# A change to a kernel

A Trainium2 kernel in Tile. Each change is traced through the code before it is run; then its result is given, and at the end why.

## The inputs

From the reference program:

~~~python
D_MODEL = 1024
BATCH = 1
SEQ = 1024
DEPTH = 2
GRID_W = 64
CTX_LEN = 256
N_FOURIER_GROUPS = 4
FOURIER_GROUP_DIM = D_MODEL // 8
FOURIER_WIDTH = N_FOURIER_GROUPS * FOURIER_GROUP_DIM
N_SGU_HEADS = 4
SGU_HEAD_DIM = D_MODEL // 8
SGU_WIDTH = N_SGU_HEADS * SGU_HEAD_DIM
CHUNK = 128
EVEN_IN_WIDTH = FOURIER_WIDTH + 2 * SGU_WIDTH
EVEN_OUT_WIDTH = FOURIER_WIDTH + SGU_WIDTH
NA_HEADS = 16
NA_HEAD_DIM = D_MODEL // NA_HEADS
WIN_H = 8
WIN_W = 16
D_FF = 2816
CONV_W = 3
N_MOD = 6
EPS = 1e-6
NEG_INF = -1e30
N_EVEN = (DEPTH + 1) // 2
N_ODD = DEPTH // 2
kernel_name = "hybrid_fourier_sgu_natten_dit"
_drawn_inputs = setup_inputs
def setup_inputs(seed: int = 0) -> dict:
    key = jax.random.key(seed)
    ks = jax.random.split(key, 24)
    nrm = jax.random.normal
    D = D_MODEL
    return {
        "x": nrm(ks[0], (BATCH, SEQ, D), jnp.float32),
        "c": nrm(ks[1], (BATCH, D), jnp.float32),
        "ctx": nrm(ks[2], (BATCH, CTX_LEN, D), jnp.float32),
        "c_ctx": nrm(ks[3], (D,), jnp.float32),
        "norm1_g": 1.0 + 0.1 * nrm(ks[4], (DEPTH, D), jnp.float32),
        "norm2_g": 1.0 + 0.1 * nrm(ks[5], (DEPTH, D), jnp.float32),
        "ada_w": 0.5 * D ** -0.5 * nrm(ks[6], (DEPTH, D, N_MOD * D), jnp.float32),
        "ada_b": 0.02 * nrm(ks[7], (DEPTH, N_MOD * D), jnp.float32),
        "even_w_in": D ** -0.5 * nrm(ks[8], (N_EVEN, D, EVEN_IN_WIDTH), jnp.float32),
        "even_w_s": CHUNK ** -0.5 * nrm(ks[9], (N_EVEN, N_SGU_HEADS, CHUNK, CHUNK), jnp.float32),
        "even_b_s": 1.0 + 0.1 * nrm(ks[10], (N_EVEN, N_SGU_HEADS, CHUNK), jnp.float32),
        "even_w_out": EVEN_OUT_WIDTH ** -0.5 * nrm(ks[11], (N_EVEN, EVEN_OUT_WIDTH, D), jnp.float32),
        "odd_w_qkv": D ** -0.5 * nrm(ks[12], (N_ODD, D, 3 * D), jnp.float32),
        "odd_q_g": 1.0 + 0.1 * nrm(ks[13], (N_ODD, NA_HEAD_DIM), jnp.float32),
        "odd_k_g": 1.0 + 0.1 * nrm(ks[14], (N_ODD, NA_HEAD_DIM), jnp.float32),
        "odd_rpb": 0.1 * nrm(ks[15], (N_ODD, NA_HEADS, 2 * WIN_H - 1, 2 * WIN_W - 1), jnp.float32),
        "odd_w_o": D ** -0.5 * nrm(ks[16], (N_ODD, D, D), jnp.float32),
        "ffn_w_up": D ** -0.5 * nrm(ks[17], (DEPTH, D, 2 * D_FF), jnp.float32),
        "ffn_conv_w": CONV_W ** -0.5 * nrm(ks[18], (DEPTH, CONV_W, D_FF), jnp.float32),
        "ffn_conv_b": 0.02 * nrm(ks[19], (DEPTH, D_FF), jnp.float32),
        "ffn_w_down": D_FF ** -0.5 * nrm(ks[20], (DEPTH, D_FF, D), jnp.float32),
    }
def setup_inputs(seed=0):
    import zlib
    import numpy as np
    out = dict(_drawn_inputs(seed))
    spreads = {}
    factors = {'ctx': 2.769,
     'even_b_s': 3.456,
     'odd_q_g': 8.0,
     'odd_k_g': 8.0,
     'odd_rpb': 29.066,
     'ffn_conv_b': 8.0}
    for name, (base, spread) in spreads.items():
        noise = np.random.default_rng([zlib.crc32(name.encode()), seed]).standard_normal(out[name].shape)
        drawn = base * np.exp(spread * noise) if base else spread * noise
        out[name] = __import__('jax').numpy.asarray(drawn.astype(out[name].dtype))
    for name, factor in factors.items():
        out[name] = (out[name] * factor).astype(out[name].dtype)
    return out
~~~

## The kernel

This version passes the check below. Parts that the changes do not touch are left out, as marked.

~~~python
import math
from contextlib import ExitStack
import concourse.bass as bass
import concourse.tile as tile
from concourse import mybir
from concourse.masks import make_identity
from concourse._compat import with_exitstack
F32 = mybir.dt.float32
F32R = mybir.dt.float32r
AF = mybir.ActivationFunctionType
ALU = mybir.AluOpType
PSUM = bass.MemoryType.PSUM
P = 128
D = 1024
KD = D // P
NL = 1024
NCX = 256
# ... lines 18 to 25 left out
ROWS = 16
CB = 8
PASSES = ((0, 0), (0, 1), (1, 0))
# ... lines 29 to 40 left out
class Squares:
    def __init__(self, net, pool):
        self.net, self.lasts, self.n = net, {}, 0
        self.acc = f32(net.t(pool, [P, 2, net.width // 2], "act", F32R, bufs=4)).rearrange("p a b -> p (a b)")
# ... lines 45 to 48 left out
    def add(self, k, b, x):
        self.n += 1
        self.lasts[b] = self.tmp[self.n % 2][:, :x.shape[1]]
        self.net.sq_add(k, self.cols(b), x, self.lasts[b])
    def get(self, b):
        return self.cols(b), self.lasts[b]
class Ffn:
# ... lines 56 to 67 left out
        self.net, self.nc, self.layer, self.xs, self.slabs, self.pool = net, net.nc, layer, xs, slabs, pool
        self.halves = HALVES[len(xs) - 1]
        self.w2 = net.width // 2
        self.acts, self.wds, self.raw, self.slots, self.hf = {}, {}, {}, {}, {}
# ... lines 72 to 74 left out
        self.sq = Squares(net, pool)
    def t(self, shape, tag, dtype=F32, bufs=None):
        return self.net.t(self.pool, shape, tag, dtype, bufs)
# ... lines 78 to 82 left out
        lo = i // 14 * h.step
        return self.slabs[i % 14][:, lo:lo + h.n]
    def begin(self):
# ... lines 86 to 89 left out
        first = {x: self.t([P, 2, 4, P], "wd", F32R, 4) for x in ("A00", "S1", "S4", "S2")}
# ... lines 91 to 96 left out
        self.first, self.busy = (self.up_weights(0, first), first), False
        for x in ("load0", "load1", "s", "A00", "S2", "S1", "S4", "A01", "S3"):
            self.first[0][x]()
    def scaled(self, s, i, k, o, r):
        nc, net = self.nc, self.net
        st, lo, n, c = self.halves[s].fresh[i]
# ... lines 103 to 105 left out
    def first_norm(self, i):
        st, lo, n, c = self.halves[0].fresh[i]
# ... lines 108 to 114 left out
        for i, (st, lo, n, c) in enumerate(self.halves[1].fresh):
# ... lines 116 to 126 left out
    def operands(self, s):
# ... lines 128 to 131 left out
        def split(op, j, x):
            net.split(self.part(s, op, j, 0), self.part(s, op, j, 1), x)
# ... lines 134 to 164 left out
    def up_weights(self, f, slots):
# ... lines 166 to 168 left out
        raw = {}
        def load(i):
            t = net.t(net.wpool, [P, KD, P], "wr", bufs=2)
            lo = i * DFF + f * P
            nc.sync.dma_start(t, up[:, lo:lo + P].rearrange("(k p) n -> p k n", p=P))
            raw[f"A{i}0"], raw[f"A{i}1"] = t[:, 0:4], t[:, 4:8]
# ... lines 175 to 177 left out
        def split(name):
            x = raw[name]
            net.split(slots[name][:, 0], slots[name][:, 1], x, nc.gpsimd if self.busy and name in self.POOL else None)
            if name == "A00":
                op(raw["A10"], x, raw["A10"], ALU.subtract)
                op(x, raw["S1"], x, ALU.subtract)
                raw["S3"], raw["S2"] = raw["A10"], x
            if name == "S1":
                op(x, raw["A01"], raw["S2"], ALU.subtract)
                raw["S4"] = x
# ... lines 188 to 190 left out
    def fetch(self, j):
        raw = self.t([P, 2, 512], "wrd")
        f, lo = j // 2 * 2, j % 2 * 512
        self.nc.sync.dma_start(raw, self.net.a["ffn_w_down"][self.layer][f * P:(f + 2) * P, lo:lo + 512]
                               .rearrange("(t p) n -> p t n", p=P))
        self.raw[j] = raw
    def down_weights(self, j):
        raw = self.raw.pop(j)
# ... lines 199 to 203 left out
    def up(self, s, f, hooks, downs, prep, beside):
# ... lines 205 to 227 left out
        cw, layer = net.convw[self.layer], self.layer
# ... lines 229 to 237 left out
        def add(o, x, y):
            nc.vector.tensor_tensor(o, x, y, ALU.add)
# ... lines 240 to 249 left out
        todo = [("P1", lambda: nc.scalar.activation(c00, x["P1"], AF.Copy)),
# ... lines 251 to 284 left out
    def down(self, s, j, d, blocks=None):
# ... lines 286 to 288 left out
        for lo, m in blocks or self.blocks(s):
            pd = net.t(net.ps, [P, 512], "pq")[:, :m]
            for i, f in enumerate(fs):
                for pi, (wp, sp) in enumerate(PASSES):
                    nc.tensor.matmul(pd, self.wds[j][i][:, wp, d % 4], self.acts[f][:, sp, lo:lo + m],
                                     start=(i == 0 and pi == 0), stop=(i == len(fs) - 1 and pi == 2))
            for st, t0, num, c in h.live:
                a, b = max(lo, c), min(lo + m, c + num)
                if a < b:
                    x = self.xs[st][d][:, t0 + a - c:t0 + b - c]
                    nc.vector.scalar_tensor_tensor(x, pd[:, a - lo:b - lo], net.mod[:, self.layer, st, 5, d:d + 1], x,
                                                   ALU.mult, ALU.add)
    def run(self, hooks, beside, early, done):
# ... lines 302 to 307 left out
        for s, norm in ((0, self.ahead()), (1, beside)):
            if s == 1:
                next(beside, None)
            for f in range(NF):
                self.up(s, f, hooks, [lambda d=d, j=f - 2: self.down(s, j, j % 2 * 4 + d) for d in range(4)]
                        if 2 <= f < NF - 1 else [], lambda: prep(f),
                        {i: lambda: next(norm, None) for i in self.BESIDE.get(f, ())})
                hooks = {}
            side = self.operands(1) if s == 0 else early()
            for d in range(4, KD):
                self.down(s, NF - 3, d)
                next(side, None)
            prep(NF)
            for b, block in enumerate(self.blocks(s) if s else [None]):
                for d in range(KD):
                    self.down(s, NF - 2 + d // 4, d, block and [block])
                    if s:
                        if d == 0:
                            for _ in side:
                                pass
                        done(d, b)
                    elif d % 3 == 0:
                        next(side, None)
            for _ in side:
                pass
class Net:
    def __init__(self, ctx, tc, a):
        self.ctx, self.tc, self.nc, self.a = ctx, tc, tc.nc, a
        self.uid = 0
    def nm(self, s):
        self.uid += 1
        return f"{s}_{self.uid}"
    def t(self, pool, shape, tag, dtype=F32, bufs=None):
        if bufs is None:
            bufs = self.psbufs.get(tag)
        kw = {} if bufs is None else {"bufs": bufs}
        return pool.tile(shape, dtype, tag=tag, name=self.nm(tag), **kw)
# ... lines 345 to 356 stand in the diff
        order = list(order)
        hooks = hooks or {}
        if by_block:
            for i, s in enumerate(srcs):
                some = [(w, outs[i:i + 1]) for w, outs in items if len(outs) > i]
                for it in [some] if not apart or i + 1 < len(srcs) else [[x] for x in some]:
                    self.proj(it, [s], order, hooks=hooks if i == 0 else None)
            return
        for ki, k in enumerate(order):
            for w, outs in items:
                for pi, (wp, sp) in enumerate(PASSES):
                    for s, o in zip(srcs, outs):
                        nc.tensor.matmul(o, w(wp, k), s(k, sp),
                                         start=(ki == 0 and pi == 0),
                                         stop=(ki == len(order) - 1 and pi == 2))
            if ki in hooks:
                hooks[ki]()
    def mm3(self, out, l, r, first=True, last=True):
        nc = self.nc
        for i, (a, b) in enumerate(PASSES):
            nc.tensor.matmul(out, l[a], r[b], start=(first and i == 0), stop=(last and i == 2))
    def columns(self, pool, name, parts):
# ... lines 379 to 381 left out
        for i, (ap, row, col) in enumerate(parts):
            (nc.sync if i % 2 == 0 else nc.scalar).dma_start(r[row:row + ap.shape[0], col:col + ap.shape[1]], ap)
            n = max(n, row + ap.shape[0])
        def rest():
            pt = self.t(self.ps, [P, 512], "pq")
            nc.tensor.transpose(pt[:, :n], r[:n, :], self.ident[:n, :n])
            c = self.t(self.cpool, [P, n], name)
            nc.vector.tensor_copy(c, pt[:, :n])
            return c
        return rest
    def setup(self, pool):
# ... lines 393 to 402 left out
        self.sT = self.t(self.apool, [P, KD, 32], "sT")
        nc.gpsimd.memset(self.sT, 0.0)
        self.ones = self.t(cp, [P, 1], "ones")
        nc.gpsimd.memset(self.ones, 1.0 / D)
        self.eps = self.t(cp, [P, 1], "eps")
        nc.gpsimd.memset(self.eps, EPS)
        self.mod = self.t(cp, [P, 2, 2, NMOD, KD], "mod")
        self.gs = self.t(cp, [P, 2, 2, 2, KD], "gs")
        def early():
            c = k1()
            nc.scalar.activation(self.sT[:, :, 0], c[:, 0:8], AF.Silu)
            nc.scalar.activation(self.sT[:, :, 1], c[:, 8:16], AF.Silu)
            self.n1g, self.n2g, self.convb = c[:, 16:32], c[:, 32:48], c[:, 48:92]
            self.adab = k2()
        def late():
            parts = [(a["ffn_conv_w"][0].rearrange("w (k p) -> (w k) p", p=P), 0, 0)]
            for i, g in enumerate(("odd_q_g", "odd_k_g")):
# ... lines 420 to 425 left out
            nc.vector.tensor_scalar(self.qg, c3[:, 66:67], -(HD ** -0.5), None, ALU.mult)
            blk = self.t(pool, [P, P], "rows", bufs=2)
            nc.gpsimd.memset(blk, 0.0)
            nc.gpsimd.memset(blk[0:HD, 0:HD], 1.0 / HD)
            nc.gpsimd.memset(blk[HD:P, HD:P], 1.0 / HD)
            self.blk = self.t(cp, [P, P], "blk", F32R)
            nc.vector.tensor_copy(self.blk, blk)
        return early, late
    def ada(self, layer, j, room):
# ... lines 435 to 444 stand in the diff
        nc.vector.tensor_copy(m, acc[:, 0:256])
        tr = self.t(self.ps, [P, 512], "pq")
        for b in range(2):
            nc.tensor.transpose(tr[:, b * P:(b + 1) * P], m[:, b * P:(b + 1) * P], self.ident)
        trv = tr[:, 0:256].rearrange("p (b q s) -> p s q b", b=2, q=4)
        bias = self.adab[:, layer * 48 + j * 8:layer * 48 + j * 8 + 8].rearrange("p (q b) -> p q b", b=2)
# ... lines 451 to 462 stand in the diff
        for i in range(n):
            nc.tensor.matmul(pm[:, i * P:(i + 1) * P], col[:, i:i + 1].broadcast_to([P, P]), self.ident,
                             start=True, stop=True)
        return pm[:, :n * P]
    def colsum(self, x):
        n = x.shape[1] // P
        pm = self.t(self.ps, [P, 512], "pq")
        for i in range(n):
            self.nc.tensor.matmul(pm[:, i:i + 1], x[:, i * P:(i + 1) * P], self.ones, start=True, stop=True)
        return pm[:, :n]
    def sq_add(self, k, acc, x, tmp):
        nc = self.nc
        nc.scalar.activation(acc if k == 0 else tmp, x, AF.Square)
        if 0 < k < KD - 1:
            nc.gpsimd.tensor_tensor(acc, acc, tmp, ALU.add)
    def presum(self, acc):
        pre = self.t(self.cpool, [P, 8], "pre", bufs=3)[:, :acc.shape[1] // P]
        self.nc.vector.tensor_copy(pre, self.colsum(acc))
        return pre
    def rstd_col(self, pre, last):
# ... lines 483 to 485 left out
        nc.vector.tensor_tensor(col, self.colsum(last), pre, ALU.add)
# ... lines 487 to 489 left out
    def spread_to(self, out, col):
        for i in range(0, col.shape[1], 4):
            n = min(4, col.shape[1] - i)
            pm = self.spread(col[:, i:i + n], n)
            self.nc.scalar.activation(out[:, i * P:i * P + pm.shape[1]], pm, AF.Copy)
    def finish(self, mats, srcs, order, update, ffn, acc, square):
        queue, cols, left = [], {}, []
        seq = (0, 2, 1) if len(srcs) == 3 else (0, 1)
        for b in seq:
            for e, w, outs in mats:
                self.proj([(w, [outs[b]])], [srcs[b]], order, hooks=queue.pop(0) if queue else None)
# ... lines 501 to 503 left out
            def sums(b=b):
                with self.tc.high_priority():
                    a, last = acc(b)
                    cols[b] = self.rstd_col(self.presum(a), last)
            def rest(b=b):
                with self.tc.high_priority():
                    self.spread_to(acc(b)[0], cols[b])
                ffn.first_norm(b // 2)
                if b == seq[-2]:
                    left.append(ffn.operands(0))
                    for _ in range(4):
                        next(left[0])
# ... lines 516 to 521 left out
    def norm_block(self, xs, r, hs, layer, n, s, scratch, pool=False):
# ... lines 523 to 545 left out
        for st, x, lo, n, c, ho in ((0, xl, 0, 512, 0, self.lat), (0, xl, 512, 512, 512, self.lat + 512),
                                    (1, xc, 0, NCX, NL, 0)):
# ... lines 548 to 552 left out
        tag, bufs = ("hs", 14) if i < 7 else ("hx", 2)
        return [self.t(self.hpool, [P, self.width], tag, F32R, bufs=bufs) for _ in range(2)]
    def xl(self):
# ... lines 556 to 558 left out
    def srcs(self, h, ctx):
        cols = [slice(self.lat + lo, self.lat + lo + 512) for lo in (0, 512)] + [slice(0, NCX)] * ctx
        return [lambda k, p, c=c: h[k][p][:, c] for c in cols]
    def even(self, h, ada, spill, ws, hooks, close):
# ... lines 563 to 565 left out
        srcs = self.srcs(h, True)
# ... lines 567 to 585 left out
        first = go(8, 9, ws=ws, hooks=hooks)
        ws = [self.weights(w_in[:, 10 * P:11 * P])]
        spill()
        with tc.tile_pool(name="sgu", bufs=1) as pool:
            def gelu_v(g, pl, pc):
# ... lines 591 to 593 left out
                def rest():
                    tl = self.t(self.ps, [P, NL], "ps")
                    tcx = self.t(self.ps, [P, 512], "pq")
                    for i in range(10):
                        o = tl[:, i * P:(i + 1) * P] if i < 8 else tcx[:, (i - 8) * P:(i - 7) * P]
                        nc.tensor.transpose(o, vt[:, i * P:(i + 1) * P], self.ident)
                    vl, vc = self.xl(), self.xc()
                    nc.scalar.activation(vl, tl, AF.Copy)
                    nc.vector.tensor_copy(vc, tcx[:, 0:NCX])
                    sq = self.t(pool, [P, NL + NCX], "vt", bufs=2)
                    nc.scalar.activation(sq[:, 0:NL], tl, AF.Square)
                    nc.scalar.activation(sq[:, NL:], tcx[:, 0:NCX], AF.Square)
                    nc.vector.tensor_reduce(ss[:, g, :], sq.rearrange("p (n c) -> p n c", c=P),
                                            mybir.AxisListType.X, ALU.add)
                    v.append((vl, vc))
# ... lines 609 to 615 left out
            def spatial():
                r3()
                for g in range(G):
                    raw = self.t(pool, [P, P], "ut", bufs=2)
# ... lines 620 to 691 left out
    def tables(self, pool):
        nc, a = self.nc, self.a
        def load(name, n, k):
            x = self.t(pool, [P, 2, k, n], name, F32R)
            nc.gpsimd.dma_start(x, a[name].rearrange("q (k p) n -> p q k n", p=P))
            return [[x[:, q, i] for q in range(2)] for i in range(k)]
# ... lines 698 to 704 left out
    def fourier(self, fl, fc, tables, pool):
# ... lines 706 to 710 left out
        streams = [(fl, NL, pl, tabs, altr, altc[:, 0:2], pm[:, 0:P], pm[:, 256:258]),
# ... lines 712 to 718 left out
        for f, L, ps, *_ in streams:
            half = L // 2
# ... lines 721 to 732 left out
        for (f, L, ps, tb, ar, ac, mid, _), es, e in zip(streams, eo, em):
            half = L // 2
# ... lines 735 to 749 left out
        for (f, L, ps, tb, ar, ac, _, end), st, ms in zip(streams, sts, mss):
            half = L // 2
            nt = half // P
            for i in range(2):
                for lt in range(nt):
                    self.mm3(ps[:, i], [st[i][:, q, lt * P:(lt + 1) * P] for q in range(2)],
                             [tb[lt][q][:, i * half:(i + 1) * half] for q in range(2)],
                             first=(lt == 0), last=(lt == nt - 1 and i == 1))
# ... lines 758 to 772 left out
    def headnorm(self, pk, n, g, pool):
        nc = self.nc
        sp = self.t(pool, [P, 2, n], f"hsp{n}", F32R, bufs=1)
# ... lines 776 to 779 left out
        def rest():
            pm = self.t(self.ps, [P, 512], "pq")[:, :n]
            for q in range(2):
                nc.tensor.matmul(pm, self.blk, sp[:, q], start=(q == 0), stop=(q == 1))
            nc.scalar.activation(r, pm, AF.Sqrt, bias=self.eps)
            nc.vector.reciprocal(r, r)
            nc.vector.scalar_tensor_tensor(r, pk, g, r, ALU.mult, ALU.mult)
            return r
# ... lines 788 to 798 left out
    def qkv(self, h, pool, ready, begun):
# ... lines 800 to 819 left out
        def vv(pr, pl, pc):
# ... lines 821 to 824 left out
            def rest():
                o = self.t(pool, [P, 2 * (NL + NCX)], "kvs", F32R, bufs=2)
                ts = [self.t(self.ps, [P, 512], tag) for tag in ("pq", "pq", "pq")]
                for i in range(10):
                    nc.tensor.transpose(ts[i // 4][:, i % 4 * P:(i % 4 + 1) * P], vt[:, i * P:(i + 1) * P], self.ident)
                for x, i0, nt in ((ts[0], 0, 4), (ts[1], 4, 4), (ts[2][:, 0:NCX], 8, 2)):
                    src = x.rearrange("p (i e c) -> p e i c", i=nt, e=2)
                    dst = [o.rearrange("p (e i q c) -> p e i q c", e=2, i=10, q=2)[:, :, i0:i0 + nt, q]
                           for q in range(2)]
                    nc.scalar.activation(dst[0], src, AF.Copy)
                    nc.vector.tensor_tensor(dst[1], src, f32(dst[0]), ALU.subtract)
                nc.sync.dma_start(self.vd[2 * pr:2 * pr + 2].rearrange("e p n -> p e n"),
                                  f32(o).rearrange("p (e n) -> p e n", e=2))
# ... lines 838 to 843 left out
        todo = []
        for pr in range(NPAIR):
            items, outs = [], []
            pc = None
            for which in range(3):
# ... lines 849 to 863 left out
                srcs = self.srcs(h, True)
# ... lines 865 to 871 left out
                todo = []
                for wh, pl, px in outs:
                    todo += qk(pr, wh, pl, px) if wh < 2 else vv(pr, pl, px)
                items, outs = [], []
            ready(pr)
        for f in todo:
            f()
    def bias_setup(self, pool):
# ... lines 880 to 882 left out
        for c0 in range(0, 8, 2):
            e = self.t(pool, [HEADS, 2, 31, 24], "rpe", bufs=1)
            nc.gpsimd.memset(e, 0.0)
            for c in range(2):
                nc.gpsimd.tensor_scalar(e[:, c, 8:23, :], r[:, :, 7 - c0 - c:31 - c0 - c], -1.0, None, ALU.mult)
# ... lines 888 to 890 left out
            yield
# ... lines 892 to 899 left out
    def att_load(self, hd):
        nc = self.nc
        pr, e = hd // 2, hd % 2
# ... lines 903 to 908 left out
        raw = self.t(self.att0, [P, ROWS, 3, 8], "braw")
        nc.sync.dma_start(raw.rearrange("p r k c -> p (r k c)"), self.bd[hd].rearrange("r c x -> (r c) x"))
# ... lines 911 to 914 left out
        for i in range(2):
            nc.sync.dma_start(f32(k[i * HD:(i + 1) * HD]), self.kd[pr, i, sl])
            nc.sync.dma_start(f32(q[i * HD:(i + 1) * HD]), self.qd[pr, 0, sl])
        nc.sync.dma_start(f32(ql), self.qd[pr, 1, sl])
        nc.sync.dma_start(f32(v).rearrange("p i s c -> p (i s c)"), self.vd[hd])
        b = self.bias[e]
        rk = raw.rearrange("p r k c -> p k r c")
        mi = self.mi.rearrange("p (k r c) -> p k r c", k=3, c=8)
        mr = self.mr.rearrange("p (r c) -> p r c", c=8).unsqueeze(1).broadcast_to([P, 2, ROWS, 8])
        for lo, n, k0, m in ((896, 2, 1, mr), (0, 3, 0, mi), (640, 2, 0, mr)):
# ... lines 925 to 931 stand in the diff
        oo, of, todo, wide, scaled, done, first_scores = [], [], [], [], [], [], []
        def keys(cb):
            loc = list(range(max(cb - 1, 0), min(cb + 2, CB)))
            return [8, 9] + loc if cb == CB - 1 else loc + [8, 9]
        def slots(cb):
            u = cb % 2
            ks = [cb + 1, cb - 1, cb] if u else [cb - 1, cb, cb + 1]
            return [k for k in ks if 0 <= k < CB] + [8, 9]
        def scores(hd, cb):
            if cb == 2 and hd + 1 < HEADS:
                tiles[hd + 1] = self.att_load(hd + 1)
            q, ql, k, v, b = tiles[hd]
            ks = keys(cb)
            s = self.t(self.ps, [P, NL], "st")
            c = slice(cb * P, (cb + 1) * P)
            if cb == CB - 1:
                runs = [(0, 8, 2), (256, cb - 1, 2)]
# ... lines 949 to 956 left out
            st[hd, cb] = s[:, runs[0][0]:runs[1][0] + runs[1][2] * P], b
            if cb % 2 == 0:
                first_scores[:] = [s]
        def biasmax(hd, cb):
            s, b = st[hd, cb]
            bo = 896 if cb == 0 else 384 if cb == CB - 1 else 0
            n = s.shape[1]
            t = self.t(pool, [P, 640], "t", bufs=4)
            m = self.t(pool, [P, 1], "m", bufs=4)
            nc.vector.tensor_tensor_reduce(out=t[:, :n], in0=s, in1=b[:, bo:bo + n], scale=1.0, scalar=3.0e38,
                                           op0=ALU.add, op1=ALU.min, accum_out=m)
            st[hd, cb] = t[:, :n], m
# ... lines 969 to 975 stand in the diff
            t, _ = st[hd, cb]
            j, u = cb // 2, cb % 2
            if u == 0:
                ph[hd, j] = self.t(pool, [P, 2, 5, 2, P], "ph", F32R, bufs=2), self.t(self.ps, [P, 512], "tx")
            tl, tx = self.t(self.ps, [P, 512], "tl"), ph[hd, j][1]
            for i, kt in enumerate(slots(cb)):
                src = t[:, keys(cb).index(kt) * P:(keys(cb).index(kt) + 1) * P]
                o = tl[:, i * P:(i + 1) * P] if kt < 8 else tx[:, (2 * (kt - 8) + u) * P:(2 * (kt - 8) + u + 1) * P]
                nc.tensor.transpose(o, src, self.ident)
            n = len(slots(cb)) - 2
            st[hd, cb] = tl[:, :n * P].rearrange("p (k q) -> p k q", q=P), ph[hd, j][0][:, :, 3 - n:3, u]
        def high(hd, cb):
            tl, v = st[hd, cb]
            nc.scalar.activation(v[:, 0], tl, AF.Copy)
        def low(hd, cb):
            tl, v = st.pop((hd, cb))
# ... lines 992 to 1001 left out
        def values(hd, j):
            p = ph.pop((hd, j))[0]
# ... lines 1004 to 1006 left out
            one = [(kt, u) for u, kt in ((0, 2 * j - 1), (1, 2 * j + 2)) if 0 <= kt < CB]
            for n, (kt, i) in enumerate(both[:3]):
                nc.tensor.matmul(po, v[:, kt], p[:, 0, i], start=(n == 0), stop=False)
            for kt, u in one:
# ... lines 1011 to 1016 left out
            st[hd, j, "o"] = po
        def upper(hd, j):
            po = st[hd, j, "o"]
            lo = self.t(pool, [P, 256], "low", bufs=1)
            nc.scalar.activation(lo[HD:P], po[HD:P], AF.Copy)
            st[hd, j, "o"] = po, lo
        def four(ap):
            return ap.rearrange("p (u r c) -> p u r c", u=2, c=8)
        def chunk(t, j):
            return t.rearrange("p (r cb c) -> p cb r c", cb=CB, c=8)[:, 2 * j:2 * j + 2]
        def add(hd, j):
            po, lo = st.pop((hd, j, "o"))
            pr, e = hd // 2, hd % 2
            if e == 0 and j == 0:
                oo.append(self.operand(pr))
                of.append(self.t(self.wpool, [P, NL], "wr", bufs=2))
            nc.vector.tensor_tensor(chunk(of[pr], j)[e * HD:(e + 1) * HD], four(po[0:HD]), four(lo[HD:P]), ALU.add)
            if e == 1:
                rc = self.t(pool, [P, 2, 2], "rc", bufs=4)
                nc.vector.reciprocal(rc, sums[pr][:, 2 * j:2 * j + 2])
                todo.append((pr, j, rc))
        def widen():
            pr, j, rc = todo.pop(0)
# ... lines 1040 to 1042 left out
            wide.append((pr, j, rb))
        def spread(s):
            pr, j, rb = wide.pop()
            for u in range(2):
                nc.tensor.transpose(s[:, 768 + u * P:768 + (u + 1) * P], rb[:, u], self.ident)
            scaled.append((pr, j, s))
        def scale():
            pr, j, s = scaled.pop()
            o = chunk(of[pr], j)
            nc.vector.tensor_tensor(o, o, four(s[:, 768:1024]), ALU.mult)
            done.append((pr, j))
        def split():
            pr, j = done.pop()
            o, h, l = (chunk(t[:, 0:NL], j) for t in (of[pr], oo[pr][0], oo[pr][1]))
            nc.scalar.activation(h, o, AF.Copy)
            nc.gpsimd.tensor_tensor(l, o, f32(h), ALU.subtract)
        order = (('S0', 0), ('w1', 3), ('H0', 1), ('L1', 4), ('R0', 0), ('F0', 2), ('T1', 1), ('E0', 1), ('F1', 2), ('A1', 4), ('T0', 0), ('c0', 2), ('S1', 0), ('X1', 2), ('V1', 3), ('M0', 0), ('w0', 2), ('c1', 2), ('E1', 1), ('Y1', 2))
        unit = dict(S=scores, T=biasmax, E=expo, F=flip, c=high, w=low)
        pair = dict(X=highx, Y=lowx, V=values, L=upper, A=add)
# ... lines 1062 to 1075 stand in the diff
                    elif f[0] == "H":
                        if done:
                            split()
                    elif 0 <= i - lag < n:
                        hd, j = pairs[i - lag]
                        if f[0] in unit:
# ... lines 1082 to 1093 stand in the diff
        dr = tc.dram_tile
        xd = dr([KD, P, NL + NCX], F32, name="xd")
        self.kd = dr([NPAIR, 2, P, NL + NCX], F32, name="kd")
        self.vd = dr([HEADS, P, 20 * HD], F32, name="vd")
        self.qd = dr([NPAIR, 2, P, NL], F32, name="qd")
        self.nd = [dr([KD, P, w // 2], F32, name=f"nd{i}") for i, w in enumerate(WIDTH)]
        self.bd = dr([HEADS, ROWS, 8, 384], F32, name="bd")
        T = NL + NCX
        pool = tc.tile_pool
        self.psbufs = {"ps": 2, "pq": 4}
        self.cpool = self.ctx.enter_context(pool(name="cpool", bufs=1))
        self.wpool = self.ctx.enter_context(pool(name="wpool", bufs=2))
        with tc.using_default_side("right"):
            self.xpool = self.ctx.enter_context(pool(name="xpool", bufs=8))
# ... lines 1108 to 1114 left out
        with tc.using_default_side("right"):
            self.apool = astack.enter_context(pool(name="ada", bufs=1))
        mstack = ExitStack()
        mp = mstack.enter_context(pool(name="mix", bufs=1))
        with pool(name="psa", bufs=2, space=PSUM) as self.ps:
            xl, xc = [self.xl() for _ in range(KD)], [self.xc() for _ in range(KD)]
            sstack = ExitStack()
            sp = sstack.enter_context(pool(name="start", bufs=1))
            early, late = self.setup(mp)
            def load(src, pool, tag, q, bufs=None):
                t = self.t(pool, [P, D], tag, bufs=bufs)
                q.dma_start(t, src)
                return t
            xn = [[load(a["x"][0, i * P:(i + 1) * P, :], self.hpool, "hs", (nc.scalar, nc.sync)[i % 2], 14)
                   for i in range(4)]]
            early()
            acc = self.t(sp, [P, T], "acc")
            h = [self.operand(i) for i in range(KD)]
            blks = self.blocks(xl, xc, h)
            def turn(i, k):
                n = len(xn[i])
                pt = self.t(self.ps, [P, 512], "pq")
                for j in range(n):
                    nc.tensor.transpose(pt[:, j * P:(j + 1) * P], xn[i][j][:, k * P:(k + 1) * P], self.ident)
                if i == 0:
                    nc.vector.tensor_copy(blks[i][2][k], pt[:, :n * P])
                else:
                    nc.scalar.activation(blks[i][2][k], pt[:, :n * P], AF.Copy)
            def rms(i):
                n = len(xn[i])
                ss = self.t(sp, [P, 4], "ssx", bufs=3)[:, :n]
                for j in range(n):
                    junk = self.t(sp, [P, D], "junk", bufs=1)
                    nc.scalar.activation(junk, xn[i][j], AF.Square, accum_out=ss[:, j:j + 1])
                nc.scalar.activation(ss, ss, AF.Sqrt, bias=self.eps, scale=1.0 / D)
                nc.vector.reciprocal(ss, ss)
                nc.scalar.activation(acc[:, blks[i][0]], self.spread(ss, n), AF.Copy)
            def norm(i):
# ... lines 1153 to 1159 stand in the diff
                turn(0, k)
            rms(0)
            for g in (first, self.ada(0, 0, room)):
# ... lines 1163 to 1170 stand in the diff
                    turn(i, k)
                rms(i)
                norm(i)
            hooks = {2: lambda: rest_of(1), 5: lambda: rest_of(2)}
            def spill():
                sstack.close()
                for k in range(KD):
                    nc.sync.dma_start(xd[k, :, 0:NL], xl[k])
# ... lines 1179 to 1186 stand in the diff
            order = (4, 5, 6, 7, 0, 1, 2, 3)
            def operand(k, src):
                y[k] = self.operand(order.index(k))
                for x, lo, n in ((src[0], self.lat, NL), (src[1], 0, NCX)):
                    self.split(y[k][0][:, lo:lo + n], y[k][1][:, lo:lo + n], x)
            for k, src in [(4 + g, b[g]) for g in range(4)] + [(g, f[g]) for g in range(3)]:
                operand(k, src)
            xl, xc, items = [], [], []
            fstack = ExitStack()
            hooks = {1: lambda: next(work), 4: lambda: (next(work), operand(3, f[3]))}
            for d in range(KD):
                x1, x2 = self.xl(), self.xc()
# ... lines 1199 to 1201 left out
                pc = self.t(self.ps, [P, 512], "pq")
                items.append((d, self.weights(a["even_w_out"][0][:, d * P:(d + 1) * P]),
                              [pl[:, 0:512], pl[:, 512:1024], pc[:, 0:NCX]]))
                xl.append(x1)
                xc.append(x2)
                if d == KD - 2:
                    continue
                blks = self.blocks(xl, xc, None)
                def update(e, i, out):
                    c, st, xs, _ = blks[i]
                    nc.vector.scalar_tensor_tensor(xs[e], out, self.mod[:, 0, st, 2, e:e + 1], xs[e],
                                                   ALU.mult, ALU.add)
                if d == KD - 1:
                    for _ in more:
# ... lines 1216 to 1218 left out
                    hooks = self.finish(items, self.srcs(y, True), order, update, ffn, sq.get,
                                        lambda e, i: sq.add(e, i, blks[i][2][e]))
                    break
                self.proj([it[1:] for it in items], self.srcs(y, True), order=order, hooks=hooks)
                if d == 0:
                    fp = fstack.enter_context(pool(name="ffn0", bufs=1))
                    more = rest(chunks[6:], lambda: self.t(fp, [P, D], "wd", bufs=4))
                    hooks = {i: lambda: next(more, None) for i in range(KD)}
                    ffn = Ffn(self, 0, (xl, xc), [t for k in order[:7] for t in y[k]], fp)
                    sq = ffn.sq
                for e, w, outs in items:
                    for i in range(3):
                        update(e, i, outs[i])
                        sq.add(e, i, blks[i][2][e])
                items = []
        self.psbufs = {"pq": 8}
        with pool(name="psb", bufs=2, space=PSUM) as self.ps:
            h = [[ffn.slabs[2 * k + q] for q in range(2)] for k in range(KD - 1)]
            wide, cols = [], []
            def scratch():
                return self.t(fp, [P, 8 * P], "wq", bufs=3)
            def beside():
                e = f32(ffn.act()).rearrange("p a b -> p (a b)")
                acc, tmp = e[:, 0:512], e[:, 512:1024]
# ... lines 1243 to 1247 left out
            def early():
                h.append(self.operand(KD - 1))
                r = self.t(fp, [P, 4, P], "ws", bufs=1).rearrange("p k n -> p (k n)")
                self.spread_to(r, cols[0])
                yield
                with tc.issue_after(ffn.tail.ins):
                    self.norm_block([x[:, 0:508] for x in xl], r[:, 0:508],
                                    [[p[:, NCX:NCX + 508] for p in hk] for hk in h], 1, 0, 0, scratch)
                yield
                wide.extend(f32(ffn.act()).rearrange("p a b -> p (a b)") for _ in range(2))
            late = ([((xl, 448, 384),), ((xl, 768, 256), (xc, 0, NCX))],
                    [((xl, 0, 508, 324, 60),), ((xl, 0, 832, 192, 64), (xc, 1, 0, NCX, 256))])
            def done(d, b):
                o, c = room(d, b), 0
# ... lines 1262 to 1264 left out
                if 0 < d < KD - 1:
                    nc.gpsimd.tensor_tensor(room(0, b), room(0, b), o, ALU.add)
            def room(d, b):
                n = 384 + 128 * b
                if d == 0 or (d == KD - 1 and b == 0):
                    lo = 384 * b if d == 0 else 896
                    return wide[0][:, lo:lo + n]
                return wide[1][:, d % 2 * 648:d % 2 * 648 + n]
            def sums(b):
                cols.append(self.rstd_col(self.presum(room(0, b)), room(KD - 1, b)))
            def norm(b):
                self.spread_to(room(0, b), cols[b + 1])
                for x, st, t0, n, c in late[1][b]:
                    ho = t0 if st else NCX + t0
                    self.norm_block([t[:, t0:t0 + n] for t in x], room(0, b)[:, c:c + n],
                                    [[p[:, ho:ho + n] for p in hk] for hk in h], 1, 0, st, scratch, b == 1)
            ffn.run(hooks, beside(), early, done)
            begun = []
            for b in range(2):
                sums(b)
                begun.append(self.qkv_begin(h, b))
# ... lines 1286 to 1288 left out
            att = ExitStack()
            with tc.using_default_side("right"):
                self.att_begin(att.enter_context(pool(name="att0", bufs=1)))
            first = []
            def ready(pr):
                if pr == 1:
                    first.append(self.att_load(0))
            with pool(name="qkv", bufs=1) as kp:
                self.qkv(h, kp, ready, begun)
        cstack.close()
# ... lines 1299 to 1309 stand in the diff
            def update(e, i, out):
# ... lines 1311 to 1317 stand in the diff
                    continue
                if d == KD - 1:
                    ffn.begin()
                    hooks = self.finish(items, self.srcs(o, False), range(KD), update, ffn, sq.get,
                                        lambda e, i: sq.add(e, i, blks[i][2][e]))
                    break
                self.proj([items[0][1:]], self.srcs(o, False))
                for i in range(2):
                    update(d, i, outs[i])
                    sq.add(d, i, blks[i][2][d])
                items = []
            def emit(d, lo, n):
                m = n // P
                ot = self.t(fp, [P, 8, P], "ot", bufs=2)
                for i0 in range(0, m, 4):
                    i1 = min(i0 + 4, m)
                    pt = self.t(self.ps, [P, 512], "pq")
                    for i in range(i0, i1):
                        nc.tensor.transpose(pt[:, (i - i0) * P:(i - i0 + 1) * P],
                                            xl[d][:, lo + i * P:lo + (i + 1) * P], self.ident)
# ... lines 1338 to 1344 left out
            def early():
                for d in range(KD):
                    emit(d, 0, 384)
                    yield
            def done(d, b):
# ... lines 1350 to 1353 left out
            ffn.run(hooks, iter(()), early, done)
@with_exitstack
def hybrid_backbone_kernel(ctx: ExitStack, tc: tile.TileContext, args, out):
    Net(ctx, tc, args).run(out)
def _constants():
# ... lines 1359 to 1364 left out
    ph = 2 * np.pi * np.outer(c, c) / P
# ... lines 1366 to 1391 left out
def kernel(**inputs):
# ... lines 1393 to 1403 left out
    for i, (shape, dtype) in enumerate(_OUTS):
        dt = _mybir.dt.from_np(_np.dtype(dtype))
        outs.append(nc.dram_tensor(f"out_{i}_dram", shape, dt, kind="ExternalOutput").ap())
# ... lines 1407 to 1410 left out
~~~

## The check

Each version is built for the chip and then run in the instruction-level simulator with its race detector on. The run must end, and the outputs must be finite and agree with the reference within bounds. A version can fail by a data race, a semaphore race, a deadlock, NaN or inf, wrong values, a read of memory that it has not written, or a refusal by the build. The simulator fills memory that was never written with NaN and refuses most reads of bytes that still belong to an earlier tile. Tile gives a tile its slot at its first write; tiles of one tag take their slots in the order in which the code first writes them, while other ready work may be reordered; a deadlock over slots is found when the kernel is built. The race detector takes semaphore waits and drains, with what follows from them, as order. Queue order serves between TensorE's matmuls and transposes, except in the row-tile case below; on another engine it does not order a compute instruction's write after an earlier compute instruction's read, whatever the distance. It also counts as data races, when nothing orders them, two engines on one PSUM bank and 32-partition quadrant, reads included; two matmuls from different row tiles of one tiling mode into one bank and quadrant; and two Pool instructions in which different Q7 cores both read or both write the same 16 partitions, the cores being counted from each operand's start partition. A wait on an engine's compute instruction covers its earlier compute instructions. Most reads of SBUF or PSUM bytes last written under another tensor's name are refused, padding included.

## Change 1, to the kernel above

~~~diff
--- before.py
+++ after.py
@@ -345,12 +345,14 @@
     def split(self, h, l, src, e=None):
         self.nc.scalar.activation(h, src, AF.Copy)
         return (e or self.nc.vector).tensor_tensor(l, src, f32(h), ALU.subtract)
-    def weights(self, src):
-        nc = self.nc
-        raw = self.t(self.wpool, [P, KD, P], "wr", bufs=2)
-        nc.sync.dma_start(raw, src.rearrange("(k p) n -> p k n", p=P))
+    def raw_weights(self, src, tag="wr"):
+        raw = self.t(self.wpool, [P, KD, P], tag, bufs=2)
+        self.nc.sync.dma_start(raw, src.rearrange("(k p) n -> p k n", p=P))
+        return raw
+    def weights(self, src, raw=None, e=None):
+        raw = self.raw_weights(src) if raw is None else raw
         w = self.t(self.wpool, [P, 2, KD, P], "wh", F32R, bufs=2)
-        self.split(w[:, 0], w[:, 1], raw)
+        self.split(w[:, 0], w[:, 1], raw, e)
         return lambda part, k: w[:, part, k, :]
     def proj(self, items, srcs, order=range(KD), by_block=False, hooks=None, apart=False):
         nc = self.nc
@@ -435,10 +437,13 @@
         nc, a = self.nc, self.a
         acc = self.t(self.ps, [P, 512], "pq")
         for k in range(KD):
-            w = room()
-            nc.sync.dma_start(w, a["ada_w"][layer, k * P:(k + 1) * P, j * D:(j + 1) * D])
+            w = [room() for _ in range(2)]
+            for i in range(2):
+                lo = j * D + i * 512
+                self.loaded = nc.sync.dma_start(w[i], a["ada_w"][layer, k * P:(k + 1) * P, lo:lo + 512])
             for q in range(4):
-                nc.tensor.matmul(acc[32 * q:32 * q + 32, 0:256], self.sT[:, k, :], w[:, 256 * q:256 * q + 256],
+                nc.tensor.matmul(acc[32 * q:32 * q + 32, 0:256], self.sT[:, k, :],
+                                 w[q // 2][:, 256 * (q % 2):256 * (q % 2) + 256],
                                  start=(k == 0), stop=(k == KD - 1), tile_position=(0, 32 * q))
             yield
         m = room()[:, 0:256]
@@ -451,12 +456,40 @@
         for s in range(2):
             nc.vector.tensor_tensor(self.mod[:, layer, s, j, :].rearrange("p (q b) -> p q b", b=2),
                                     trv[:, s], bias, ALU.add)
+        self.gains(layer, j, (0, 1))
+    def gains(self, layer, j, streams):
+        nc = self.nc
         if j in (1, 4):
             n = 0 if j == 1 else 1
             g = (self.n1g if n == 0 else self.n2g)[:, layer * 8:layer * 8 + 8]
-            for s in range(2):
+            for s in streams:
                 nc.vector.scalar_tensor_tensor(self.gs[:, layer, n, s, :], self.mod[:, layer, s, j, :], 1.0, g,
                                                ALU.add, ALU.mult)
+    def ada_sums(self, layer, j, room):
+        nc, a = self.nc, self.a
+        acc = room()
+        for half in range(2):
+            x = acc[:, half * 512:half * 512 + 512]
+            lo = j * D + half * 512
+            for k in range(0, KD, 2):
+                w = room().rearrange("p (t n) -> p t n", t=2)
+                nc.sync.dma_start(w, a["ada_w"][layer, k * P:(k + 2) * P, lo:lo + 512].rearrange("(t p) n -> p t n", p=P))
+                for i in range(2):
+                    c = self.sT[:, k + i, 0:1]
+                    if k + i == 0:
+                        nc.vector.tensor_scalar(x, w[:, i], c, None, ALU.mult)
+                    else:
+                        nc.vector.scalar_tensor_tensor(x, w[:, i], c, x, ALU.mult, ALU.add)
+                yield
+        def rest():
+            tr = self.t(self.ps, [P, 512], "pq")
+            for e in range(KD):
+                nc.tensor.matmul(tr[:, e:e + 1], acc[:, e * P:(e + 1) * P], self.ones, start=True, stop=True)
+            b = layer * 48 + j * 8
+            nc.vector.scalar_tensor_tensor(self.mod[:, layer, 0, j, :], tr[:, 0:KD], float(D),
+                                           self.adab[:, b:b + 8], ALU.mult, ALU.add)
+            self.gains(layer, j, (0,))
+        return rest
     def spread(self, col, n):
         nc = self.nc
         pm = self.t(self.ps, [P, 512], "pq")
@@ -925,7 +958,7 @@
             nc.gpsimd.tensor_tensor(b[:, lo:lo + n * P].rearrange("p (k r c) -> p k r c", k=n, c=8),
                                     rk[:, k0:k0 + n], m, ALU.add)
         return q, ql, k, v, b
-    def attention(self, pool, first):
+    def attention(self, pool, first, xl):
         nc = self.nc
         self.att1 = pool
         tiles, st, ph, sums = {0: first}, {}, {}, {}
@@ -969,7 +1002,7 @@
         def expo(hd, cb):
             t, m = st[hd, cb]
             pr, e = hd // 2, hd % 2
-            if e == 0 and cb == 0:
+            if e == 0 and cb == 0 and pr > 0:
                 sums[pr] = self.t(pool, [P, CB, 2], "sums", bufs=2)
             nc.scalar.activation(t, t, AF.Exp, bias=m, scale=-1.0, accum_out=sums[pr][:, cb, e:e + 1])
         def flip(hd, cb):
@@ -1062,14 +1095,24 @@
         pairs = [(hd, j) for hd in range(HEADS) for j in range(CB // 2)]
         n = len(pairs)
         engines = mybir.EngineType
+        proj = []
+        sums[0] = self.t(pool, [P, CB, 2], "sums", bufs=2)
+        def project(k):
+            if k == 0:
+                proj.append(self.t(self.ps, [P, NL], "st"))
+            w, out = proj
+            for pi, (wp, sp) in enumerate(PASSES):
+                for i, src in enumerate(self.srcs(oo, False)):
+                    nc.tensor.matmul(out[:, i * 512:(i + 1) * 512], w(wp, k), src(k, sp),
+                                     start=(k == 0 and pi == 0), stop=(k == KD - 1 and pi == 2))
         with self.tc.manual_schedule(engines={engines.PE, engines.DVE, engines.Activation}):
             for i in range(n + max(lag for _, lag in order)):
-                if i % 2 == 1 and todo and not wide:
+                if (i % 2 == 1 or i >= n) and todo and not wide:
                     widen()
                 for f, lag in order:
                     if f[0] == "R":
-                        if i < n and wide and i % 2 == 0:
-                            spread(first_scores[0])
+                        if wide and (i >= n or i % 2 == 0):
+                            spread(first_scores[0] if i < n else self.t(self.ps, [P, NL], "st"))
                     elif f[0] == "M":
                         if scaled:
                             scale()
@@ -1082,12 +1125,24 @@
                             unit[f[0]](hd, 2 * j + int(f[1]))
                         else:
                             pair[f[0]](hd, j)
+                if i == n - 12:
+                    raw = self.raw_weights(self.a["odd_w_o"][0][:, 0:P], "wh")
+                if i == n - 1:
+                    proj.append(self.weights(None, raw, nc.gpsimd))
+                if i == n:
+                    project(0)
+                elif i > n:
+                    project(2 * (i - n) - 1)
+                    if i < n + 4:
+                        project(2 * (i - n))
             while todo or wide:
                 if not wide:
                     widen()
                 spread(self.t(self.ps, [P, NL], "st"))
                 scale()
                 split()
+            project(KD - 1)
+            nc.vector.scalar_tensor_tensor(xl[0], proj[1], self.mod[:, 1, 0, 2, 0:1], xl[0], ALU.mult, ALU.add)
         return oo
     def run(self, out):
         nc, tc, a = self.nc, self.tc, self.a
@@ -1153,7 +1208,7 @@
                 c, st, xs, hs = blks[i]
                 self.norm_block(xs, acc[:, c], hs, 0, 0, st, lambda: self.t(sp, [P, 512], "nt", bufs=4))
             def room():
-                return self.t(mp, [P, D], "adaw", bufs=3)
+                return self.t(mp, [P, 512], "adaw", bufs=6)
             first = self.ada(0, 1, room)
             for k in range(KD):
                 next(first)
@@ -1163,8 +1218,9 @@
                 for _ in g:
                     pass
             w = [self.weights(a["even_w_in"][0][:, g * P:(g + 1) * P]) for g in (8, 9)]
-            for lo, n, src in ((0, 4, a["x"][0, 512:]), (4, 2, a["ctx"][0])):
-                xn.append([load(src[i * P:(i + 1) * P], sp, f"xn{lo + i}", nc.sync) for i in range(n)])
+            with tc.issue_after(self.loaded.ins):
+                for lo, n, src in ((0, 4, a["x"][0, 512:]), (4, 2, a["ctx"][0])):
+                    xn.append([load(src[i * P:(i + 1) * P], sp, f"xn{lo + i}", nc.sync) for i in range(n)])
             norm(0)
             def rest_of(i):
                 for k in range(KD):
@@ -1179,8 +1235,24 @@
                     nc.sync.dma_start(xd[k, :, NL:], xc[k])
                 late()
             def rest(chunks, room):
+                left = []
                 for layer, j in chunks:
-                    yield from self.ada(layer, j, room)
+                    if layer == 0 or j < 2:
+                        yield from self.ada(layer, j, room)
+                    else:
+                        one = self.ada_sums(layer, j, room)
+                        for i in range(KD):
+                            next(one)
+                            if i == 3:
+                                while left:
+                                    left.pop()()
+                            yield
+                        try:
+                            next(one)
+                        except StopIteration as e:
+                            left.append(e.value)
+                for fn in left:
+                    fn()
             chunks = [(0, j) for j in (2, 3, 4, 5)] + [(1, j) for j in (1, 0, 2, 3, 4, 5)]
             f, b, work = self.even(h, rest(chunks[:6], room), spill, w, hooks, mstack.close)
             y = {}
@@ -1299,11 +1371,11 @@
         self.psbufs = {"st": 2, "tl": 2, "tx": 1, "po": 1}
         self.hpool = self.ctx.enter_context(pool(name="hpool1", bufs=1))
         self.width, self.lat = WIDTH[0], 0
-        with pool(name="att", bufs=1) as ap, pool(name="psc", bufs=2, space=PSUM) as self.ps:
-            o = self.attention(ap, first[0])
+        with pool(name="att", bufs=1, reuse_waits="tile") as ap, pool(name="psc", bufs=2, space=PSUM, reuse_waits="tile") as self.ps:
+            o = self.attention(ap, first[0], xl)
         att.close()
         self.psbufs = {"pq": 8}
-        with pool(name="psd", bufs=2, space=PSUM) as self.ps, pool(name="ffn1", bufs=1) as fp:
+        with pool(name="psd", bufs=2, space=PSUM, reuse_waits="tile") as self.ps, pool(name="ffn1", bufs=1) as fp:
             ffn = Ffn(self, 1, (xl,), [t for k in range(KD - 1) for t in o[k]], fp)
             sq = ffn.sq
             blks = self.blocks(xl, None, None)
@@ -1311,7 +1383,9 @@
                 xs = blks[i][2]
                 nc.vector.scalar_tensor_tensor(xs[e], out, self.mod[:, 1, 0, 2, e:e + 1], xs[e], ALU.mult, ALU.add)
             items = []
-            for d in range(KD):
+            for i in range(2):
+                sq.add(0, i, blks[i][2][0])
+            for d in range(1, KD):
                 outs = [self.t(self.ps, [P, 512], "pq") for _ in range(2)]
                 items.append((d, self.weights(a["odd_w_o"][0][:, d * P:(d + 1) * P]), outs))
                 if d == KD - 2:
~~~

### Trace

1. Hunks in order.
 - `raw_weights`/`weights`: optional raw tile and engine, tags "wr" and "wh".
 - `ada`: two [P,512] loads per k, and `self.loaded`.
 - `gains`: split out by stream.
 - `ada_sums`: VectorE accumulation in `room()` tiles, one "pq" bank at the end.
 - `attention` takes `xl`; `expo` no longer allocates `sums[0]`.
 - Attention loop: the tail trips i >= n now widen and spread, and `project` accumulates odd_w_o block 0 in an "st" tile.
 - `room`: [P,512] with 6 bufs.
 - The x/ctx loads go under `issue_after`.
 - `rest`: uses `ada_sums` for layer 1, j >= 2.
 - Pools get `reuse_waits="tile"`; the final loop starts at d = 1.

2. `ada` with halves. For q = 0..3 the operand is `w[q // 2][:, 256 * (q % 2):...]`, so q = 0,1 read half 0 at 0 and 256, and q = 2,3 read half 1. Each half is loaded from `lo = j*D + i*512`, so the columns agree. Six slots of 2 KiB equal three of 4 KiB. `m = room()[:, 0:256]` fits in 512 columns. Closed.

3. Which room does `ada_sums` get? `chunks[:6]` is (0,2)..(0,5),(1,1),(1,0), all through `ada` with 512-wide rooms. `chunks[6:]` is (1,2)..(1,5), with the "wd" room of [P, D]. `rearrange("p (t n) -> p t n", t=2)` gives [P,2,512], matching the DMA. The widths agree.

4. Generator counts. `ada_sums` yields 2 halves × 4 steps = 8 times; `rest` calls `next(one)` 8 times, and the ninth raises StopIteration carrying the closure. An `acc` is read by its closure at i == 3 of the next chunk, or at the end. At most two of the four "wd" slots are then held by sums, leaving two for loads; the slots come from a free pool, so the loads proceed. The final `for fn in left` runs before `more` is exhausted. No stall follows.

5. Values. `tr[:, e]` is the partition sum times 1/D, then `float(D)` and `adab[:, b + e]`. Old column q*256+b*128+p maps to index 2q+b, which is e. Each one-column matmul has start=True; the Trainium skill's PSUM page says this clears bits and not data, so earlier columns survive. Only one input of the VectorE operation lies in PSUM. Stream 1 of layer 1, j >= 2 is not written; the printed layer-1 readers for j >= 2, such as `mod[:, 1, 0, 2]` and `net.mod[..., st, 5, ...]` with `(xl,)`, use stream 0. No printed reader misses it.

6. `issue_after(self.loaded.ins)`: the loaded DMA is the last of ada(0,0), which needs none of the xn loads. No cycle.

7. "wh" use. `raw` of 4 KiB occupies one 8 KiB slot at i = 52, and w takes the other at i = 63. The Pool operand is SBUF only. After the split, raw's slot serves d = 1 and w's slot serves d = 2. Legal and sufficient.

8. "st" slots in the tail, n = 64, trips to i = 67. At i = 64, S1 of pair 63 is held until T1; R0 takes the other slot and M0 releases it; `project(0)` then takes one. At 65..67 each spread uses the remaining slot and is scaled before the next. No slot is missing from the free pool. `project` runs k = 0 at 64; 1,2 at 65; 3,4 at 66; 5,6 at 67; and 7 after the while loop. All eight k occur once, with start at 0 and stop at 7.

9. Are all of `oo` split before use? A chunk travels todo → wide → scaled → done → `split`. Within a trip the order is widen at the top, then H0 (split), R0 (spread), A1 (add), M0 (scale). In steady state hd = 13 (pairs 52..55) is added at i = 56..59 and widened at 57, 59, 61, 63. So (6,3) sits in `wide` at i = 64.
 - i = 64: todo is empty; H0 finds `done` empty, since (6,2) was scaled at 62 and split at 63. R0 spreads (6,3), A1 adds (7,0), M0 scales: done = [(6,3)].
 - i = 65: widen (7,0); H0 splits (6,3); R0 and M0: done = [(7,0)]; A1 adds (7,1).
 - i = 66: widen (7,1); H0 splits (7,0); done = [(7,1)]; A1 adds (7,2).
 - i = 67: widen (7,2); H0 splits (7,1); R0 and M0: done = [(7,2)]; A1 adds (7,3).
 The loop ends with todo = [(7,3)], wide = [], done = [(7,2)].

10. The drain: `while todo or wide` runs once. `widen()` takes (7,3), `spread` and `scale()` append it, so done = [(7,2),(7,3)]. `split` does `pr, j = done.pop()`, which takes the last entry, (7,3). Then todo and wide are both empty and the loop exits. (7,2) is left in `done`. No printed line later calls `split`.
 In the old code R required `i < n`, so (6,3) stayed in `wide` from i = 64, nothing was widened, `done` was empty on entering the drain, and each pass emptied it. The old invariant no longer holds.

11. Consequence. For pair 7, `chunk(t, 2)` covers cb = 4,5, which is 16 columns in each row of 64, or 256 of 1024 columns of both `oo[7][0]` and `oo[7][1]`. The only printed writers of these tiles are the activation and the gpsimd subtract in `split`. `project(KD - 1)` reads `src(7, sp)` over columns 0:512 and 512:1024, both parts, so it covers the missing 256. `oo[7]` is a fresh "hx" tile of `hpool1`, so these bytes are unwritten or belong to an earlier tile. The later projections d = 1..7 read the same columns.

12. Remaining: `sums[0]` is allocated before the loop, and `expo` allocates only for pr > 0; two slots as before. Skipping d = 0 in the last loop is matched by `sq.add(0, ...)`, and `xl[0]` is updated at the end of attention. The effect of `reuse_waits="tile"` cannot be read from the printed lines.

13. Weighing: the missing split of (7,2) follows from list contents alone and happens on every schedule. Nothing found earlier fails the build or races. The forecast is that the TensorE read of `oo[7]` in `project(7)` is refused as a read of memory not written by that tile. NaN or wrong outputs would only be its later form.

Verdict before the run: it reads memory that it has not written, or goes out of bounds (chance of passing: 4 in 100).

### Result

The version read memory that it had not written, or went out of bounds.

~~~text
RuntimeError: Attempt to read data for sbuf tensor hx_2890_19931 (id: 1611) accessed memory that's potentially conflicting with
  - hs_478_2925 (line 344, id: 380)
~~~

## Trying a fix

Steps 10 and 11 found this: hx_2890_19931 is an `oo[7]` tile, and its unsplit chunk (7, 2) still shows bytes of hs_478_2925, allocated through line 344. The drain has to empty `done`, whose length the new tail trips make two; patching there keeps those trips.

~~~diff
--- before.py
+++ after.py
@@ -1141,5 +1141,6 @@
                 spread(self.t(self.ps, [P, NL], "st"))
                 scale()
-                split()
+                while done:
+                    split()
             project(KD - 1)
             nc.vector.scalar_tensor_tensor(xl[0], proj[1], self.mod[:, 1, 0, 2, 0:1], xl[0], ALU.mult, ALU.add)
~~~

The drain pass now splits (7, 3) and then (7, 2), so both parts of `oo[7]` are fully written before `project(KD - 1)`. The two splits touch disjoint columns and take no new slot, and the PSUM tiles stay as counted. What remains is a fault hidden behind the refusal: the later part of the kernel, the unseen effect of `reuse_waits="tile"`, and the race detector on the tail. None shows in the printed lines, so passing is likely. Chance of passing: 85 in 100.

The patched version passed the check.

The pass confirms that the missing split was the only thing the check still objected to, and leaves the new tail trips, `project` and the pool options in place. It cures the fault: the columns are now written, in either order, since the two splits touch disjoint chunks. It adds no wait of its own and gives up no part of the change. The patched version was not run on a chip.

## Why change 1 failed

The rule that decides is the stated check: for most reads a tile's bytes have to be written under its own name before they are read, and the simulator refuses most reads of bytes that still belong to an earlier tile.

Before the change `R` needed `i < n`, so `done` was empty when the drain began, and one `split` per pass was enough. A chip would be harmed (not run): by the code nothing writes those columns, so the projection would use stale data.

The trace in hindsight. Steps 9 to 11 decided it: running trips 64 to 67 by hand gives the queue contents, the pair numbers and the 256 columns, and all agree when recounted. The effect of `reuse_waits="tile"` (step 12) was left open, and step 5 rested on printed layer-1 readers only. The pass of the patched version, which keeps these changes, shows that the check objects to neither.

To carry over. When a software-pipelined loop's tail is changed to advance more stages, list the contents of every stage queue at loop exit and check that the drain empties each one, including the last queue, and from which end it pops.
